# A change to a kernel

A Trainium2 kernel in Tile. Each change is traced through the code before it is run; then its result is given, and at the end why.

## The inputs

From the reference program:

~~~python
D_MODEL = 2048
BATCH = 1
SEQ = 256
DEPTH = 2
CHUNK = 64
Q_BLOCK = 128
N_MIXERS = 2
CONV_WIDTH = 31
N_HEADS = 16
QK_NOPE_DIM = 128
QK_ROPE_DIM = 64
V_HEAD_DIM = 128
Q_LORA_RANK = 512
KV_LORA_RANK = 512
D_FF = 4 * D_MODEL
ROPE_THETA = 10000.0
NORM_EPS = 1e-6
LN_EPS = 1e-5
N_CONV_LAYERS = (DEPTH + 1) // 2
N_MLA_LAYERS = DEPTH // 2
kernel_name = "hybrid_conformer_conv_mla_sqrelu_trunk"
_drawn_inputs = setup_inputs
def setup_inputs(seed: int = 0) -> dict:
    key = jax.random.key(seed)
    ks = iter(jax.random.split(key, 32))
    f32 = jnp.float32
    def dense(shape, fan_in):
        return jax.random.normal(next(ks), shape, f32) * (fan_in ** -0.5)
    def gain(shape):
        return 1.0 + 0.02 * jax.random.normal(next(ks), shape, f32)
    def bias(shape):
        return 0.02 * jax.random.normal(next(ks), shape, f32)
    Nc, Nm, D = N_CONV_LAYERS, N_MLA_LAYERS, D_MODEL
    x = jax.random.normal(next(ks), (BATCH, SEQ, D), f32)
    positions = jnp.broadcast_to(jnp.arange(SEQ, dtype=jnp.int32)[None, :], (BATCH, SEQ))
    return {
        "x": x,
        "positions": positions,
        "norm_mixer_g": gain((DEPTH, D)),
        "norm_mlp_g": gain((DEPTH, D)),
        "conv_w_pw1": dense((Nc, D, 2 * D), D),
        "conv_b_pw1": bias((Nc, 2 * D)),
        "conv_w_dw": dense((Nc, CONV_WIDTH, D), CONV_WIDTH),
        "conv_b_dw": bias((Nc, D)),
        "conv_ln_g": gain((Nc, D)),
        "conv_ln_b": bias((Nc, D)),
        "conv_w_pw2": dense((Nc, D, D), D),
        "conv_b_pw2": bias((Nc, D)),
        "mla_w_in": dense((Nm, D, Q_LORA_RANK + KV_LORA_RANK + QK_ROPE_DIM), D),
        "mla_q_norm_g": gain((Nm, Q_LORA_RANK)),
        "mla_kv_norm_g": gain((Nm, KV_LORA_RANK)),
        "mla_w_q_up": dense((Nm, Q_LORA_RANK, N_HEADS * (QK_NOPE_DIM + QK_ROPE_DIM)), Q_LORA_RANK),
        "mla_w_kv_up": dense((Nm, KV_LORA_RANK, N_HEADS * (QK_NOPE_DIM + V_HEAD_DIM)), KV_LORA_RANK),
        "mla_w_o": dense((Nm, N_HEADS * V_HEAD_DIM, D), N_HEADS * V_HEAD_DIM),
        "mlp_w1": dense((DEPTH, D, D_FF), D),
        "mlp_w2": dense((DEPTH, D_FF, D), D_FF),
        "final_norm_g": gain((D,)),
    }
def setup_inputs(seed=0):
    import zlib
    import numpy as np
    out = dict(_drawn_inputs(seed))
    spreads = {}
    factors = {'norm_mixer_g': 4.019,
     'conv_b_pw1': 4.105,
     'conv_ln_g': 3.94,
     'conv_ln_b': 4.626,
     'conv_b_pw2': 2.671,
     'mla_q_norm_g': 8.0,
     'mla_kv_norm_g': 8.0,
     'final_norm_g': 2.905}
    for name, (base, spread) in spreads.items():
        noise = np.random.default_rng([zlib.crc32(name.encode()), seed]).standard_normal(out[name].shape)
        drawn = base * np.exp(spread * noise) if base else spread * noise
        out[name] = __import__('jax').numpy.asarray(drawn.astype(out[name].dtype))
    for name, factor in factors.items():
        out[name] = (out[name] * factor).astype(out[name].dtype)
    return out
~~~

## The kernel

This version passes the check below. Parts that the changes do not touch are left out, as marked.

~~~python
import math
from contextlib import ExitStack
from fractions import Fraction
import concourse.bass as bass
import concourse.tile as tile
from concourse import mybir
from concourse._compat import with_exitstack
from concourse.masks import make_identity
F32 = mybir.dt.float32
F32R = mybir.dt.float32r
BF16 = mybir.dt.bfloat16
I32 = mybir.dt.int32
AF = mybir.ActivationFunctionType
ALU = mybir.AluOpType
AX = mybir.AxisListType
P = 128
D = 2048
KC = D // P
T = 2
S = T * P
FF = 4 * D
NB = 512
NNB = D // NB
W = 31
PAD = W - 1
H = 16
DN = 128
DR = 64
DV = 128
QR = 512
KR = 512
CHUNK = 64
PARTS = 4
PAD_CONST = 24
PAD_SMALL = 32
PAD_RIGHT = 48
PAD_KV = 8
PAD_O = 56
WB = 6
LOOK = WB // 2 - 1
LAST_PE = 22
SIDE = 2
# ... lines 43 to 57 stand in the diff
LN_EPS = 1e-5
SCALE = (DN + DR) ** -0.5
NEG = -1.0e30
TWO_PI = 2.0 * math.pi
def two_pi_parts(n, bits=6):
    rest = Fraction("6.283185307179586476925286766559005768394338798750")
    parts, lsb = [], Fraction(1, 8)
    for _ in range(n):
        q = (rest // lsb) * lsb
        parts.append(float(q))
        rest -= q
        lsb /= 1 << bits
    return parts
PI_PARTS = two_pi_parts(9)
@with_exitstack
def trunk_kernel(
    ctx: ExitStack,
    tc: tile.TileContext,
    x: bass.AP,
    positions: bass.AP,
    norm_mixer_g: bass.AP,
    norm_mlp_g: bass.AP,
    conv_w_pw1: bass.AP,
    conv_b_pw1: bass.AP,
    conv_w_dw: bass.AP,
    conv_b_dw: bass.AP,
    conv_ln_g: bass.AP,
    conv_ln_b: bass.AP,
    conv_w_pw2: bass.AP,
    conv_b_pw2: bass.AP,
    mla_w_in: bass.AP,
    mla_q_norm_g: bass.AP,
    mla_kv_norm_g: bass.AP,
    mla_w_q_up: bass.AP,
    mla_w_kv_up: bass.AP,
    mla_w_o: bass.AP,
    mlp_w1: bass.AP,
    mlp_w2: bass.AP,
    final_norm_g: bass.AP,
    inv_freq: bass.AP,
    out: bass.AP,
):
    nc = tc.nc
    PSUM = bass.MemoryType.PSUM
    const = ctx.enter_context(tc.tile_pool(name="const", bufs=1))
    main = ctx.enter_context(tc.tile_pool(name="main", bufs=1))
    wpool = ctx.enter_context(tc.tile_pool(name="wpool", bufs=2))
    small = ctx.enter_context(tc.tile_pool(name="small", bufs=2))
    psum, psum_cx = {}, [ExitStack()]
    def repool(name, **banks):
        psum_cx[0].close()
        psum_cx[0] = ExitStack()
        psum.clear()
        for kind, n in banks.items():
            psum[kind] = psum_cx[0].enter_context(tc.tile_pool(name=kind + name, bufs=n, space=PSUM, reuse_waits="tile"))
    ctx.callback(lambda: psum_cx[0].close())
    const.tile([P, PAD_CONST], F32, name="pad_const")
    small.tile([P, PAD_SMALL], F32, tag="pad_small", name="pad_small", bufs=1)
    edge = ctx.enter_context(tc.tile_pool(name="edge", bufs=1, side="right"))
# ... lines 117 to 119 left out
    def nm(s):
        uid[0] += 1
        return f"{s}_{uid[0]}"
    def acc_tile():
        return psum["acc"].tile([P, NB], F32, tag="acc", name=nm("acc"))
    def tr_tile():
        return psum["tr"].tile([P, NB], F32, tag="tr", name=nm("tr")) if "tr" in psum else acc_tile()
    def load(srcs, nj, pool=None):
        shape = [P, nj, sum(src.shape[-1] for src in srcs)]
        if pool is None:
            raw = wpool.tile(shape, F32, tag="raw", name=nm("raw"), bufs=3)
        else:
            raw = pool.tile(shape, F32, tag="more", name=nm("raw"), bufs=1)
        at = 0
# ... lines 134 to 137 left out
    def split_half(raw, h, eng):
        _, nj, cols = raw.shape
        js = slice(h * nj // 2, (h + 1) * nj // 2)
        hi = wpool.tile([P, nj // 2, cols], F32R, tag="hi", name=nm("hi"), bufs=WB)
        lo = wpool.tile([P, nj // 2, cols], F32R, tag="lo", name=nm("lo"), bufs=WB)
        nc.scalar.activation(hi, raw[:, js, :], AF.Copy)
        eng.tensor_tensor(lo, raw[:, js, :], hi.bitcast(F32), op=ALU.subtract)
# ... lines 145 to 147 left out
        parts = [split_half(raw, h, eng) for h in range(2)]
# ... lines 149 to 162 left out
    def hi_part(ps, hi, scale=1.0):
        nc.scalar.activation(hi, ps, AF.Copy, scale=scale)
    def lo_part(ps, hi, lo, scale=None):
        if scale is None:
            nc.vector.tensor_tensor(lo, ps, hi.bitcast(F32), op=ALU.subtract)
        else:
            nc.vector.scalar_tensor_tensor(
                out=lo, in0=ps, scalar=scale, in1=hi.bitcast(F32), op0=ALU.mult, op1=ALU.subtract
# ... lines 171 to 223 left out
    def stage_rows(pool, srcs, queue):
        stage = pool.tile([P, P], F32, tag="stage", name=nm("stage"), bufs=6)
        at = 0
# ... lines 227 to 235 left out
    n_vecs, n_vecs2 = (sum(r for _, r in v) for v in (vec_rows, vec_rows2))
# ... lines 237 to 243 left out
    def right_pool(name, bufs):
        xt_cx[0].close()
        xt_cx[0] = ExitStack()
        return xt_cx[0].enter_context(tc.tile_pool(name=name, bufs=bufs, side="right", reuse_waits="tile"))
    ctx.callback(lambda: xt_cx[0].close())
    def open_xt(name):
        pool = right_pool(name, 1)
        xt[:] = [
            pool.tile([P, KC // NNB, 2 * S], F32R, name=nm("xt")) for _ in range(NNB)
# ... lines 253 to 257 left out
    scratch = main.tile([P, NB], F32, name="scratch")
    xh_kt = lambda k, t: xh(k)[:, t * P : (t + 1) * P]
    xl_kt = lambda k, t: xl(k)[:, t * P : (t + 1) * P]
    def residual_stage(last, gain, r_scale=None):
        ssq = small.tile([P, T, NNB], F32, tag="ssq", name=nm("ssq")) if last else None
        def add(n, ps, t):
            sl = slice(n * NB, (n + 1) * NB)
# ... lines 265 to 267 left out
                nc.vector.scalar_tensor_tensor(
                    out=xs[:, t, sl], in0=ps[t], scalar=r_scale[:, t : t + 1], in1=xs[:, t, sl],
                    op0=ALU.mult, op1=ALU.add,
                )
        def prepare(n, only=None):
            sl = slice(n * NB, (n + 1) * NB)
            if last:
                if gain is not None:
                    for j in range(2):
                        to_T(xs, 4 * n + 2 * j, xh, xl, gain)
                for t in range(T) if only is None else [only]:
                    nc.scalar.activation(scratch, xs[:, t, sl], AF.Square, accum_out=ssq[:, t, n : n + 1])
        return ssq, add, prepare
    def product_A(w, k_lo, nk, hi, lo, add, prepare, blocks=range(NNB), due=(), finish=None, before=None):
        due = list(due)
        for n in blocks:
            ps = [acc_tile() for _ in range(T)]
            n_end = 3 if finish is not None and n == blocks[-1] else 0
            wjs = []
            def products(u, t):
                for j in range(4):
                    k = 4 * u + j
                    mm3(ps[t], hi(k, t), lo(k, t), *wjs[u](j), k == 0, k == nk - 1)
            for u in range(nk // 4):
                wjs.append(load_split([rows(w, k_lo + 4 * u, 4, n * NB, NB)], 4))
                if u < nk // 4 - n_end:
                    for j in range(4):
                        k = 4 * u + j
                        for t in range(T):
                            mm3(ps[t], hi(k, t), lo(k, t), *wjs[u](j), k == 0, k == nk - 1)
                while due:
                    prepare(due.pop(0))
                if u == 0 and n_end:
                    before()
            if n_end:
                for t in range(T):
                    for u in range(nk // 4 - n_end, nk // 4):
                        products(u, t)
                    add(n, ps, t)
                    prepare(n, t)
                    finish(t)
            else:
                for t in range(T):
                    add(n, ps, t)
                due.append(n)
        while due:
            prepare(due.pop(0))
    NPAIR = FF // P // PARTS // 2
    A11, A22, A12, S3, S1, S2, S4 = range(7)
    class Unit:
        def __init__(self, src, nj, chunks):
# ... lines 319 to 331 stand in the diff
            if len(raws) < len(units):
                unit = units[len(raws)]
# ... lines 334 to 339 stand in the diff
                return
            done[0] += 1
            unit, c = chunks[n]
            held = late[:]
            late.clear()
            more = unit.chunks[c].prep(raws[unit], parts.setdefault(unit, {}))
            if more is not None:
                late.append(more)
            for fn in held:
                fn()
            if c == unit.last_read:
                start(homes[unit])
        for home in (None, None, None, pool):
# ... lines 353 to 361 stand in the diff
                    late.pop(0)()
                for fn in todo[: 2 if n < len(chunks) - 1 else None]:
                    todo.remove(fn)
                    fn()
            chunk.run(parts[unit])
            if chunk.now is not None:
                chunk.now()
            todo += chunk.after
        while todo:
            todo.pop(0)()
# ... lines 372 to 378 stand in the diff
            return first_tiles.pop("f", None) or mp.tile([P, 8, P], F32, tag="W", name=nm("W"), bufs=1)
# ... lines 380 to 385 stand in the diff
                    def prep(raw, parts):
                        parts[h] = [a.rearrange("p a (j n) -> p (a j) n", n=P) for a in hi_lo(2)]
                        split_into(parts[h], raw[:, 8 * h : 8 * h + 8, :])
                    def run(parts):
                        if not ps:
                            ps.append(acc_tile())
                        wh, wl = parts.pop(h)
                        for j in range(8):
                            k = 8 * h + j
                            nc.tensor.matmul(ps[0], wh[:, j, :], xhl(k), start=k == 0, stop=False)
                            nc.tensor.matmul(ps[0][:, :S], wl[:, j, :], xh(k), start=False, stop=k == KC - 1)
                    def out():
                        if b == 0:
                            held["u"] = u_tile()
# ... lines 400 to 406 stand in the diff
            def add():
# ... lines 408 to 413 stand in the diff
                    held["f"] = f = f_tile()
                    nc.scalar.activation(f[:, 0:4, :].rearrange("p (b t) n -> p b (t n)", b=2), v, AF.Square)
                    held["src"], shape, tag, n = f[:, 1:8, :], [P, 7, P], "s", N_S
# ... lines 417 to 423 stand in the diff
                    f = held["f"]
                    nc.vector.tensor_tensor(
                        f[:, 4:6, :], f[:, 0:1, :].broadcast_to([P, 2, P]), f[:, 1:3, :], op=ALU.subtract
                    )
                    nc.vector.tensor_tensor(f[:, 6, :], f[:, 1, :], f[:, 5, :], op=ALU.subtract)
                    nc.vector.tensor_tensor(f[:, 7, :], f[:, 3, :], f[:, 6, :], op=ALU.subtract)
# ... lines 430 to 435 stand in the diff
            last_seven = max(sevens)
            last_plain = max(p for p in range(NPAIR) if p not in sevens)
            last = q == PARTS - 1
            if last and not made_stage:
# ... lines 440 to 449 stand in the diff
                    out=xs[:, t, sl], in0=src, scalar=r2[:, t : t + 1], in1=xs[:, t, sl], op0=ALU.mult, op1=ALU.add
                )
            def mm(name, sh, sl, mh, ml, stop):
                if name not in banks:
                    banks[name] = acc_tile()
                mm3(banks[name], sh, sl, mh, ml, name not in seen, stop)
                seen.add(name)
# ... lines 457 to 493 stand in the diff
                    for n in (nb, na):
                        for p, parts in kept:
                            for k in range(2):
                                plain(p, k, parts[k], n, t)
                        xs_add(n, banks[outs[t, n]], t)
                        prepare(n, t)
                    finish(nssq, t)
            def next_prepare():
                if pre:
                    fn, n = pre.pop(0)
                    fn(n)
            def plain_unit(p):
                def chunk(k):
                    def prep(raw, parts):
                        parts[k] = hi_lo(2)
                        split_into(parts[k], raw[:, k, :].rearrange("p (b n) -> p b n", b=2))
                    def run(parts):
                        if tail and p >= NPAIR - 3:
                            if k == 0:
                                kept.append((p, parts))
# ... lines 514 to 522 stand in the diff
                    if k == 1 and p == last_plain and not tail:
                        return Chunk(prep, run, now=end)
                    return Chunk(prep, run, after)
                return [chunk(k) for k in range(2)], 1
# ... lines 527 to 539 stand in the diff
                    parts["one"] = hi_lo(1)
                    nc.vector.tensor_tensor(
                        tt[0], x[0][:, 0:1, :].broadcast_to([P, 2, NB]), x[0][:, 1:3, :], op=ALU.add
                    )
                    split_into(parts["one"], x[0][:, 1:2, :])
                def two(raw, parts):
                    parts["two"] = hi_lo(2)
                    split_into(parts["two"], x[0][:, 2:4, :])
                def t13(raw, parts):
                    parts["t13"] = hi_lo(2)
                    split_into(parts["t13"], tt[0])
                    for i in range(2):
                        nc.vector.tensor_tensor(tt[0][:, i, :], tt[0][:, 0, :], x[0][:, 2 + i, :], op=ALU.add)
                def t24(raw, parts):
# ... lines 554 to 571 stand in the diff
                unit = Unit(rows(w2, 2 * (q * NPAIR + p), 2, na * NB, 2 * NB), 2, chunks)
                unit.last_read = last_read
                made.append(unit)
            return made
        with ExitStack() as cx:
            mp = cx.enter_context(tc.tile_pool(name=f"mp{layer}", bufs=1, reuse_waits="tile"))
            todo, chunks = [], []
            def norm():
                r = rms_rstd(ssq, NNB, D, "n")
                nc.vector.tensor_tensor(r2, r, r, op=ALU.mult)
            def put(unit, cs=None):
                chunks.extend((unit, c) for c in (range(len(unit.chunks)) if cs is None else cs))
            def ups(hs, q):
                end = norm if q == 0 else last_w1 if q == PARTS - 1 else None
                return [
                    unit for p in MADE[layer][q]
                    for unit in up_units(hs, q, p, [end] if p == MADE[layer][q][-1] and end is not None else [])
                ]
            hs, run = {}, ({}, set())
            for unit in ups(hs, 0):
                put(unit)
            for q in range(PARTS):
                now, hs = hs, {}
                more = ups(hs, q + 1) if q < PARTS - 1 else []
# ... lines 596 to 616 stand in the diff
                    if final:
# ... lines 618 to 624 stand in the diff
        cv2 = cx.enter_context(tc.tile_pool(name="cv2", bufs=2, reuse_waits="tile"))
        ln_g = vecs2[:, 0:KC]
        ln_b = vecs2[:, KC : 2 * KC]
        g_q = vecs2[:, 2 * KC : 2 * KC + QR // P]
        g_kv = vecs2[:, 2 * KC + QR // P :]
        NW = W * KC // 4
        w_dw = cv.tile([P, W * KC], F32, name="w_dw")
        vecs_rows = stage_rows(cv, vec_rows, nc.scalar)
        xn = cv.tile([P, T, D], F32, tag="tok", name="xn")
        b2 = cv.tile([P, D], F32, name="b2")
        cn = cv.tile([P, T, D], F32, tag="tok", name="cn")
        sh = cv.tile([P, KC, S], F32R, name="sh")
        sl_ = cv.tile([P, KC, S], F32R, name="sl_")
        stats = cv.tile([P, T, KC // 2, 6], F32, name="stats")
        UC = 2
        NU = UC * KC
        raws, wjs = {}, {}
        def conv_load(n):
            if n < NU:
                c, k = n // UC, n % UC * 8
                raws[n] = load(
                    [rows(conv_w_pw1[0], k, 8, c * P, P), rows(conv_w_pw1[0], k, 8, D + c * P, P)], 8
                )
            elif n < NU + KC // 2:
                raws[n] = load([rows(conv_w_pw2[0], 2 * (n - NU), 2, 0, 2 * NB)], 2)
        def conv_half(n, h):
            if n < NU + KC // 2:
                wjs[n, h] = split_half(raws[n], h, nc.gpsimd if 0 < n + h and (n, h) < (NU + 1, 1) else nc.vector)
        def conv_split(n):
            conv_half(n, 0)
            conv_half(n, 1)
        def conv_w(n, j):
            half = raws[n].shape[1] // 2
            hi, lo = wjs[n, j // half]
            return hi[:, j % half, :], lo[:, j % half, :]
        def conv_mm(c, k0, nk=4):
            for k in range(k0, k0 + nk):
                wh, wl = conv_w(UC * c + k // 8, k % 8)
                for b in range(2):
                    bs = slice(b * P, (b + 1) * P)
                    o = pss[c][b][:, :S]
                    nc.tensor.matmul(o, wh[:, bs], xh(k), start=k == 0, stop=False)
                    nc.tensor.matmul(o, wh[:, bs], xl(k), start=False, stop=False)
                    nc.tensor.matmul(o, wl[:, bs], xh(k), start=False, stop=k == KC - 1)
        pss, ubs, pcs, cas, cts, sides, left = {}, {}, {}, {}, {}, {}, {}
        rest = lambda c: LAST_REST[c - KC + 3] if c > KC - 4 else REST[min(c, 2)]
        n_side = lambda c: LAST_SIDE[c - KC + 3] if c > KC - 4 else SIDE
        tap = lambda c, w: w_dw[:, w * KC + c : w * KC + c + 1]
        def sum_tile():
            return psum["sum"].tile([P, NB], F32, tag="sum", name=nm("sum"))
        def ca_part(c):
# ... lines 676 to 678 left out
        def glu(c):
            ub = ubs[c] = cv2.tile([P, PAD + S], F32, tag="ub", name=nm("ub"), bufs=3)
            (nc.vector if c == KC - 1 else nc.gpsimd).memset(ub[:, 0:PAD], 0.0)
            sg = cv2.tile([P, S], F32, tag="sg", name=nm("sg"), bufs=1)
            va, ga = pss.pop(c)
# ... lines 684 to 688 left out
            else:
                vb = cv2.tile([P, S], F32, tag="vb", name=nm("vb"), bufs=1)
                nc.scalar.activation(vb, va[:, :S], AF.Identity, bias=b_pw1[:, c : c + 1])
                nc.gpsimd.tensor_tensor(ub[:, PAD:], vb, sg, op=ALU.mult)
        def product(c, w):
            pr = cv2.tile([P, S], F32, tag="tp", name=nm("tp"), bufs=sum(LAST_SIDE))
            nc.scalar.activation(pr, ubs[c][:, w : w + S], AF.Copy, scale=tap(c, w))
            return pr
        def diag(c, w):
            dg = cv2.tile([P, P], F32, tag="dg", name=nm("dg"), bufs=LAST_PE)
            nc.scalar.activation(dg, ident, AF.Copy, scale=tap(c, w))
# ... lines 700 to 706 left out
        def start_sum(c):
# ... lines 708 to 714 left out
            else:
                pcs[c] = acc_tile()[:, :S]
                o = sum_tile()[:, :S]
                last_sum.append(o)
# ... lines 719 to 722 left out
            left[c] = list(range(w + n, W))
            left[c].insert(min(JOIN, len(left[c]) - 1), None)
        def side_sum(c):
            ps = sides[c]
            step = 1
            while step < len(ps):
# ... lines 729 to 731 left out
        def dve_tap(c):
            w = left[c].pop(0)
# ... lines 734 to 743 left out
            if not left[c]:
                if c == KC - 1:
                    half = cv2.tile([P, S], F32, tag="half", name=nm("half"), bufs=1)
# ... lines 747 to 755 left out
        def dve_taps(c, fill):
            n, last = 0, turns.get("last")
            lead = 0 if c in (0, KC - 1) else LEAD
            while sum(len(v) for v in left.values()) > rest(c):
# ... lines 760 to 762 left out
                if ready[-1] == KC - 1 and len(left[KC - 1]) == 1 and len(ready) > 1:
                    ready.pop()
                k = next((k for k in ready[:2] if k != last), None)
                if fill and (k is None or n >= FILL_AT[c == KC - 1]):
                    fill.pop(0)()
# ... lines 768 to 773 left out
                last = turns["last"] = k
                n += 1
            while fill:
                fill.pop(0)()
# ... lines 778 to 786 left out
        def ln_stats(c):
            fill = []
            if c % 2 == 1:
                ct = cts[c // 2]
                for t in range(T):
                    fill.append(
                        lambda t=t: nc.vector.bn_stats(stats[:, t, c // 2, :], ct[:, t * S : (t + 1) * S])
                    )
                fill.append(lambda: nc.scalar.activation(
                    cn[:, :, (c - 1) * P : (c + 1) * P], ct.rearrange("p (t n) -> p t n", t=T), AF.Copy
# ... lines 797 to 801 left out
        for i in range(4):
            w_rows.append(cv.tile([P, P], F32, tag="stage", name=nm("stage"), bufs=6))
# ... lines 804 to 808 left out
        with tc.manual_schedule():
# ... lines 810 to 817 left out
            for n in range(NNB):
                nc.vector.bn_stats(xst[:, n, :], xs[:, 0, n * NB : (n + 1) * NB])
# ... lines 820 to 828 left out
            def norm0(n):
                for t in range(T):
                    nc.vector.tensor_scalar(
                        xn[:, t, n * NB : (n + 1) * NB], xs[:, t, n * NB : (n + 1) * NB],
# ... lines 833 to 845 left out
            pss[0] = [acc_tile() for _ in range(2)]
# ... lines 847 to 861 left out
            for c in range(1, KC + 1):
# ... lines 863 to 867 left out
                if c < KC:
                    pss[c] = [acc_tile() for _ in range(2)]
# ... lines 870 to 888 left out
                if c < KC:
                    conv_mm(c, 8)
                    if c > KC - 4:
                        dgs.extend(diag(KC - 1, w) for w in range(len(dgs), min(len(dgs) + 8, LAST_PE)))
# ... lines 893 to 908 left out
            ps2 = [[acc_tile() for _ in range(T)] for _ in range(2)]
            def ln_norm(jj):
                ks = slice(2 * jj * P, (2 * jj + 2) * P)
                for t in range(T):
                    nc.vector.tensor_scalar(
                        cn[:, t, ks], cn[:, t, ks], scalar1=mv[:, t, 0:1], scalar2=rl[:, t : t + 1],
                        op0=ALU.subtract, op1=ALU.mult,
                    )
            def ln_swish(jj):
# ... lines 918 to 932 left out
                nc.scalar.activation(sh[:, ks, :], sp, AF.Copy)
                nc.vector.tensor_tensor(sl_[:, ks, :], sp, sh[:, ks, :].bitcast(F32), op=ALU.subtract)
# ... lines 935 to 942 left out
            for m in range(NP):
# ... lines 944 to 947 left out
                for j in range(2):
                    k = 2 * m + j
                    wh, wl = conv_w(NU + m, j)
                    for b in range(2):
                        bs = slice(b * NB, (b + 1) * NB)
                        for t in range(T):
                            mm3(ps2[b][t], sh_kt(k, t), sl_kt(k, t), wh[:, bs], wl[:, bs], k == 0, k == KC - 1)
# ... lines 955 to 959 left out
                sl = slice(i * NB, (i + 1) * NB)
                nc.vector.tensor_tensor(xs[:, t, sl], xs[:, t, sl], b2[:, sl], op=ALU.add)
        ssq, add, prepare = residual_stage(True, g_mlp[0])
# ... lines 963 to 965 left out
        product_A(conv_w_pw2[0], 0, KC, sh_kt, sl_kt, add, prepare, range(2, NNB), range(2))
    HR = DR // 2
    with tc.tile_pool(name="rt", bufs=1, reuse_waits="tile") as rt:
# ... lines 969 to 982 left out
        def turns(dst, src, unit):
            nc.vector.tensor_scalar(
                dst, src, scalar1=1.0 / (TWO_PI * unit), scalar2=MAGIC, op0=ALU.mult, op1=ALU.add
            )
            nc.vector.tensor_scalar(dst, dst, scalar1=MAGIC, scalar2=unit, op0=ALU.subtract, op1=ALU.mult)
# ... lines 988 to 1018 left out
    with ExitStack() as cx:
        at = cx.enter_context(tc.tile_pool(name="at", bufs=1, reuse_waits="tile"))
        at2 = cx.enter_context(tc.tile_pool(name="at2", bufs=2, reuse_waits="tile"))
        def rope(dst, src, t, nh, eng):
# ... lines 1023 to 1025 left out
            m = [at2.tile([P, 4, HR], F32, tag=f"m{i}", name=nm("m"), bufs=1)[:, :nh, :] for i in range(4)]
# ... lines 1027 to 1030 left out
            eng.tensor_tensor(dst[:, :, 0:HR], m[0], m[1], op=ALU.subtract)
# ... lines 1032 to 1038 left out
        units, pieces = [], {}
        def unit(key, srcs, shape):
            pieces[key] = len(units)
            units.append((srcs, shape))
        for u in range(KC // 2):
            unit(("kv", u), [rows(mla_w_in[0], 2 * u, 2, QR, 2 * NKV)], [P, 2, 2 * NKV])
        for u in range(KC // 4):
            unit(("q", u), [rows(mla_w_in[0], 4 * u, 4, 0, QR)], [P, 4, QR])
        def kv_unit(g, i):
            unit(("kvu", g, i), [rows(mla_w_kv_up[0], 0, NJ, (g * HG + 2 * i) * (DN + DV), 2 * (DN + DV))],
                 [P, NJ, 2 * (DN + DV)])
        def q_units(g):
# ... lines 1051 to 1053 left out
            for u in (qn, qp) if g == 1 else (qp, qn):
                unit(*u)
# ... lines 1056 to 1064 left out
        for m in range(H // 2):
            unit(("o", m), [rows(mla_w_o[0], 2 * m, 2, 0, 2 * NB)], [P, 2, 2 * NB])
        raws, parts = {}, {}
        def u_load(n):
            if n < len(units):
                srcs, shape = units[n]
                raw = raws[n] = wpool.tile(shape, F32, tag="raw", name=nm("raw"), bufs=3)
                for i, src in enumerate(srcs):
# ... lines 1073 to 1076 left out
        def u_split(n, h):
            if n < len(units):
                parts[n, h] = split_half(raws[n], h, nc.vector)
        def w_at(key, j):
            n = pieces[key]
            half = units[n][1][1] // 2
            hi, lo = parts[n, j // half]
            return hi[:, j % half, :], lo[:, j % half, :]
        def start_unit(key, h):
            n = pieces[key]
            pending.append((n + LOOK, h))
        pending = []
        def prefetch(n=9):
            while pending and n > 0:
                n -= 1
                u, h = pending.pop(0)
# ... lines 1093 to 1111 left out
        nc.scalar.activation(kpB[DR:, :], mk[DR:, :], AF.Copy)
        for i in range(2):
            for j in range(HG):
                nc.scalar.activation(qpB[i][DR:, j, :], mq[DR:, :], AF.Copy)
# ... lines 1116 to 1177 left out
        def qp_piece(g, t):
# ... lines 1179 to 1186 left out
            nc.scalar.activation(qr, o.rearrange("p (h n) -> p h n", h=HG), AF.Copy)
# ... lines 1188 to 1190 left out
            later.append([4 if g == 0 else 3, lambda: qp_parts(qp, hl)])
# ... lines 1192 to 1200 left out
        def qp_parts(qp, hl):
            hi_part(qp, hl[:, :, 0, :])
            nc.gpsimd.tensor_tensor(hl[:, :, 1, :], qp, hl[:, :, 0, :].bitcast(F32), op=ALU.subtract)
        def qp_turn(g, m):
# ... lines 1205 to 1216 left out
            nc.scalar.activation(qpAs[g][:, hs, :], o, AF.Copy)
            nc.scalar.activation(qpB[g % 2][:DR, hs, :], o[:DR], AF.Copy)
# ... lines 1219 to 1250 left out
        def weights(h):
            pr, zs = prs[h], zss.pop(h)
# ... lines 1253 to 1256 left out
        def weights_turn(h):
            pr = prs.pop(h)
# ... lines 1259 to 1262 left out
            nc.scalar.activation(pT, pt[:, : 3 * P], AF.Copy)
        def values(h):
            g, i = divmod(h, HG)
            pT = pTs.pop(h)
# ... lines 1267 to 1275 left out
        def o_piece(k):
            m, j = divmod(k, 2)
            if k == 0:
                ps_o.extend([[acc_tile() for _ in range(T)] for _ in range(2)])
            start_unit(("o", m), j)
            wh, wl = w_at(("o", m), j)
            for b in range(2):
                bs = slice(b * NB, (b + 1) * NB)
                for t in range(T):
                    mm3(ps_o[b][t], oh_kt(k, t), ol_kt(k, t), wh[:, bs], wl[:, bs], k == 0, k == H - 1)
        with tc.manual_schedule():
# ... lines 1287 to 1293 left out
            ps = [[acc_tile() for _ in range(2)] for _ in range(T)]
            for k in range(KC):
# ... lines 1296 to 1298 left out
                if k in (4, 8):
                    due.pop(0)()
# ... lines 1301 to 1307 left out
            for t in range(T):
                for i in range(2):
                    nc.scalar.activation(
                        ckv[:, t, i * NKV : (i + 1) * NKV], ps[t][i][:, :NKV], AF.Copy, scale=r[:, t : t + 1]
                    )
            ps = [acc_tile() for _ in range(T)]
            for k in range(KC):
# ... lines 1315 to 1323 left out
                if k == 3:
                    normed(ckv, KR, sq)
                    kps = []
                    for t in range(T):
                        kp = at2.tile([P, 1, DR], F32, tag="kp", name=nm("kp"), bufs=1)
# ... lines 1329 to 1333 left out
                        kps.append(hhl.rearrange("p a b -> p (a b)").bitcast(F32))
# ... lines 1335 to 1338 left out
                if k == 13:
# ... lines 1340 to 1343 left out
                    nc.scalar.activation(kpA, pt[:, :S], AF.Copy)
                    nc.scalar.activation(kpB[:DR, :], pt[:DR, S:], AF.Copy)
            cq = at.tile([P, T, QR], F32, tag="cx", name="cq")
            for t in range(T):
                nc.scalar.activation(cq[:, t, :], ps[t], AF.Copy, scale=r[:, t : t + 1])
            sq = squares(cq, QR)
            gp.append(right_pool("gp", 2))
# ... lines 1351 to 1374 left out
            for g in range(NG):
                for i in range(HG):
                    h = g * HG + i
                    n = -(-len(work) // (HG - i))
                    todo, work = work[:n], work[n:]
                    scores(h)
                    piece(todo.pop(0))
                    prefetch(1)
                    piece(todo.pop(0))
# ... lines 1384 to 1391 left out
                    for w in todo:
# ... lines 1393 to 1407 left out
        ssq, add, prepare = residual_stage(True, g_mlp[1])
# ... lines 1409 to 1411 left out
        product_A(mla_w_o[0], 0, H, oh_kt, ol_kt, add, prepare, range(2, NNB), range(2))
# ... lines 1413 to 1417 left out
    def gained(t, n):
        sl = slice(n * NB, (n + 1) * NB)
        nc.vector.tensor_tensor(xs[:, t, sl], xs[:, t, sl], fin["g"][:, sl], op=ALU.mult)
    def finish(ssq, t):
# ... lines 1422 to 1426 left out
        nc.vector.scalar_tensor_tensor(
            out=part[t], in0=ssq[:, t, n : n + 1], scalar=1.0 / D, in1=part[t], op0=ALU.mult, op1=ALU.add
        )
        n = NNB - 2
        nc.vector.tensor_scalar(v, ssq[:, t, n : n + 1], scalar1=1.0 / D, scalar2=part[t], op0=ALU.mult, op1=ALU.add)
# ... lines 1432 to 1436 left out
        for n in range(NNB):
            ob = xs[:, t, n * NB : (n + 1) * NB]
            if n >= NNB // 2:
                nc.vector.scalar_tensor_tensor(
                    out=ob, in0=ob, scalar=y, in1=fin["g"][:, n * NB : (n + 1) * NB], op0=ALU.mult, op1=ALU.mult
                )
            else:
                nc.scalar.activation(ob, ob, AF.Copy, scale=y)
            nc.sync.dma_start(out[0, t * P : (t + 1) * P, n * NB : (n + 1) * NB], ob)
    part = []
    def before(ssq):
        for t in range(T):
# ... lines 1449 to 1451 left out
            part.append(m)
# ... lines 1453 to 1460 left out
def kernel(**inputs):
# ... lines 1462 to 1468 left out
    for name, a in given.items():
        arrays[f"in_{name}"] = a
        args.append(nc.dram_tensor(f"in_{name}", a.shape, mybir.dt.from_np(a.dtype), kind="ExternalInput").ap())
    args.append(nc.dram_tensor("out_0", (1, S, D), F32, kind="ExternalOutput").ap())
# ... lines 1473 to 1476 left out
~~~

## The check

Each version is built for the chip and then run in the instruction-level simulator with its race detector on. The run must end, and the outputs must be finite and agree with the reference within bounds. A version can fail by a data race, a semaphore race, a deadlock, NaN or inf, wrong values, a read of memory that it has not written, or a refusal by the build. The simulator fills memory that was never written with NaN and refuses most reads of bytes that still belong to an earlier tile. Tile gives a tile its slot at its first write; tiles of one tag take their slots in the order in which the code first writes them, while other ready work may be reordered; a deadlock over slots is found when the kernel is built.

## Change 1, to the kernel above

~~~diff
--- before.py
+++ after.py
@@ -43,15 +43,14 @@
 LAST_SIDE = (3, 6, 4)
 JOIN = 14
 LEAD = 7
-LOOK_UP = 5
 REST = (16, 18, 22)
 LAST_REST = (20, 17, 0)
 FILL_AT = (5, 15)
-MIX, MIX_ALL = (2, 1, 1, 2, 1, 1, 2), (2, 1, 1, 1, 1, 1, 1, 2)
-N_S, N_G = 7, 6
-SEVENS = tuple(((3, 4, 5, 6, 7),) * 3 + (last,) for last in ((0, 2, 4), (0, 2)))
-MADE = tuple(((0, 3, 1, 4, 2, 5, 6, 7),) * 3 + (last,) for last in ((0, 1, 2, 3, 5, 4, 6, 7), range(8)))
-LATE_G = ((6, 7), (5, 6, 7))
+ORDERS = "STSTSTOSTSTSTSTT", "TSTSTSTOSTSTSTST"
+N_S, N_G = 9, 2
+SEVENS = tuple(((0, 1, 3, 4, 5, 6, 7),) * 3 + (last,) for last in ((0, 2, 4), (0, 2)))
+MADE = tuple((range(8),) * 3 + (last,) for last in ((0, 1, 2, 3, 5, 4, 6, 7), range(8)))
+LATE_G = ((3, 5, 6, 7), (3, 4, 5, 6, 7))
 N_WARM = 14
 N_WARM_LN = (8, 26, 14)
 EPS = 1e-6
@@ -319,13 +318,13 @@
             self.src, self.nj, self.chunks = src, nj, chunks
     class Chunk:
         def __init__(self, prep, run, after=(), now=None):
-            self.prep, self.run, self.after, self.now, self.tight = prep, run, after, now, False
+            self.prep, self.run, self.after, self.now = prep, run, after, now
     def hi_lo(n):
         return [wpool.tile([P, n, NB], F32R, tag=c, name=nm(c), bufs=WB) for c in ("hi", "lo")]
     def split_into(parts, src):
         nc.scalar.activation(parts[0], src, AF.Copy)
         nc.vector.tensor_tensor(parts[1], src, parts[0].bitcast(F32), op=ALU.subtract)
-    def stream(chunks, todo, pool):
+    def stream(chunks, todo, blocked, pool):
         units = list(dict.fromkeys(unit for unit, _ in chunks))
         raws, parts, late, homes = {}, {}, [], {}
         def start(home):
@@ -334,6 +333,9 @@
                 homes[unit] = home
                 raws[unit] = load([unit.src], unit.nj, home)
         done = [0]
+        def next_step():
+            if todo and (todo[0] not in blocked or blocked[todo[0]]()):
+                todo.pop(0)()
         def prep():
             n = done[0]
             if n == len(chunks):
@@ -353,9 +355,9 @@
             start(home)
         for n, (unit, c) in enumerate(chunks):
             chunk = unit.chunks[c]
-            while done[0] < min(n + (LOOK_UP if chunk.tight else WB), len(chunks)):
-                if todo:
-                    todo.pop(0)()
+            while done[0] < min(n + WB, len(chunks)):
+                for _ in range(2 if len(todo) > 4 else 1):
+                    next_step()
                 prep()
             if done[0] == len(chunks):
                 while late:
@@ -372,7 +374,7 @@
     def mlp(layer, ssq, next_gain, finish=None, before=None, last_w1=None):
         w1, w2 = mlp_w1[layer], mlp_w2[layer]
         r2 = small.tile([P, T], F32, tag="r2", name=nm("r2"))
-        made_stage, pre, first_tiles = [], [], {}
+        made_stage, pre, first_tiles, blocked, n_s = [], [], {}, {}, [0]
         def u_tile():
             return first_tiles.pop("u", None) or mp.tile([P, 2, 2 * S], F32, tag="U", name=nm("U"), bufs=2)
         def f_tile():
@@ -380,6 +382,7 @@
         def up_units(hs, q, p, extra):
             sevens = SEVENS[layer][q]
             held = {}
+            large = p in sevens or (q == PARTS - 1 and p in LATE_G[layer])
             def up_unit(b):
                 ps = []
                 def chunk(h):
@@ -400,7 +403,7 @@
                         nc.scalar.activation(held["u"][:, b, :], ps[0], AF.Copy)
                     if h == 0:
                         return Chunk(prep, run)
-                    return Chunk(prep, run, [add, square, forms, part] + extra if b == 1 else [], now=out)
+                    return Chunk(prep, run, [add, lambda: None, square, forms, part] + extra if b == 1 else [], now=out)
                 unit = Unit(rows(w1, 0, KC, ((q * NPAIR + p) * 2 + b) * P, P), KC, [chunk(h) for h in range(2)])
                 unit.last_read = 1
                 return unit
@@ -408,6 +411,7 @@
                 v = held["u"][:, :, :S]
                 nc.vector.tensor_tensor(v, v, held["u"][:, :, S:], op=ALU.add)
             def square():
+                n_s[0] += large
                 v = held["u"][:, :, :S]
                 nc.scalar.activation(v, v, AF.Relu)
                 if p in sevens:
@@ -417,7 +421,7 @@
                 else:
                     nc.scalar.activation(v, v, AF.Square)
                     held["src"], shape = v, [P, 2, S]
-                    tag, n = ("s", N_S) if q == PARTS - 1 and p in LATE_G[layer] else ("g", N_G)
+                    tag, n = ("s", N_S) if large else ("g", N_G)
                 held["hl"] = [mp.tile(shape, F32R, tag=tag + c, name=nm(tag + c), bufs=n) for c in "hl"]
             def forms():
                 if p in sevens:
@@ -430,6 +434,8 @@
             def part():
                 hs[p] = held["hl"]
                 split_into(hs[p], held["src"])
+            if large:
+                blocked[square] = lambda: n_s[0] < N_S
             return [up_unit(b) for b in range(2)]
         def down_units(hs, q, n2, held, final):
             sevens = SEVENS[layer][q]
@@ -440,10 +446,11 @@
                 made_stage.append(residual_stage(True, next_gain, r2))
             nssq, _, prepare = made_stage[0] if last else (None, None, None)
             na, nb = 2 * n2, 2 * n2 + 1
+            ends = (1, nb), (1, na), (0, nb), (0, na)
             banks, seen = held
             outs = {(1, nb): "P2", (1, na): "Q3", (0, nb): "P4", (0, na): "Q0"}
             tail = last and n2 == NNB // 2 - 1 and finish is not None
-            kept = []
+            kept, kept_uv = [], []
             def xs_add(n, src, t):
                 sl = slice(n * NB, (n + 1) * NB)
                 nc.vector.scalar_tensor_tensor(
@@ -457,37 +464,30 @@
             def plain(p, k, part, n, t):
                 gh, gl = (a[:, k, t * P : (t + 1) * P] for a in hs[p])
                 bs = n - na
-                mm(outs[t, n], gh, gl, part[0][:, bs, :], part[1][:, bs, :], (final or (t, n) == (0, na)) and p == last_plain and k == 1)
+                mm(outs[t, n], gh, gl, part[0][:, bs, :], part[1][:, bs, :], (last or (t, n) == (0, na)) and p == last_plain and k == 1)
             def early():
-                while todo:
-                    todo.pop(0)()
-                s1, s5 = (a[:, i, :] for a in [u_tile()] for i in range(2))
-                uv = mp.tile([P, 2, NB], F32, tag="W", name=nm("W"), bufs=1)
-                u, v = uv[:, 0, :], uv[:, 1, :]
+                u, v = (kept_uv[0][:, i, :] for i in range(2))
                 def first():
-                    nc.scalar.activation(s1, banks["P1"], AF.Copy)
-                    nc.scalar.activation(s5, banks["Q5"], AF.Copy)
-                    nc.vector.tensor_tensor(u, s1, banks["Q6"], op=ALU.subtract)
+                    nc.vector.tensor_tensor(u, u, banks["Q6"], op=ALU.subtract)
                     nc.vector.tensor_tensor(v, u, banks["Q7"], op=ALU.subtract)
                 def second():
-                    xs_add(nb, s1, 1)
+                    xs_add(nb, banks["P1"], 1)
                     xs_add(nb, v, 0)
                 def third():
-                    nc.vector.tensor_tensor(u, s5, u, op=ALU.subtract)
-                    nc.vector.tensor_tensor(v, s5, v, op=ALU.subtract)
+                    nc.vector.tensor_tensor(u, banks["Q5"], u, op=ALU.subtract)
+                    nc.vector.tensor_tensor(v, banks["Q5"], v, op=ALU.subtract)
                 def fourth():
                     xs_add(na, u, 1)
                     xs_add(na, v, 0)
                 return [first, second, third, fourth]
             def end():
-                if not final:
+                if not last:
                     xs_add(na, banks.pop("Q0"), 0)
                     seen.remove("Q0")
                     return
                 for t, n in ((0, nb), (1, nb), (1, na), (0, na)):
                     xs_add(n, banks[outs[t, n]], t)
-                if last:
-                    pre.extend((prepare, n) for n in (na, nb))
+                pre.extend((prepare, n) for n in (na, nb))
             def finale():
                 before(nssq)
                 for t in range(T):
@@ -514,9 +514,8 @@
                             if p == last_plain and k == 1:
                                 finale()
                             return
-                        for t in range(T):
-                            for n in (na, nb):
-                                plain(p, k, parts[k], n, t)
+                        for t, n in ends:
+                            plain(p, k, parts[k], n, t)
                     after = []
                     if p == NPAIR - 2 and last and n2 == NNB // 2 - 1:
                         after = [next_prepare]
@@ -527,13 +526,29 @@
             def seven_unit(p):
                 x, tt = [], []
                 gh_gl = lambda f: (a[:, f, :] for a in hs[p])
+                closing = final and p == last_seven
                 def run(names):
                     def fn(parts):
                         for name, f, key, i in names:
                             part = parts[key]
                             mm(name, *gh_gl(f), part[0][:, i, :], part[1][:, i, :],
-                               final and p == last_seven and name in ("P1", "Q5", "Q6", "Q7"))
+                               closing and (not last or name in ("P1", "Q5", "Q6", "Q7")))
                     return fn
+                def close_one():
+                    kept_uv.append(mp.tile([P, 2, NB], F32, tag="W", name=nm("W"), bufs=1))
+                    nc.scalar.activation(kept_uv[0][:, 0, :], banks["P1"], AF.Copy)
+                def close_two():
+                    for t, n in ((1, nb), (1, na)):
+                        xs_add(n, banks[outs[t, n]], t)
+                def close_four():
+                    while todo and last:
+                        todo.pop(0)()
+                    first, *others = early()
+                    if not last:
+                        xs_add(nb, banks["P4"], 0)
+                    todo[:0] = [first, *others]
+                def leave():
+                    n_s[0] -= 1
                 def one(raw, parts):
                     x.append(raw.rearrange("p j (b n) -> p (j b) n", b=2))
                     tt.append(mp.tile([P, 2, NB], F32, tag="T", name=nm("T"), bufs=1))
@@ -554,18 +569,17 @@
                     parts["t24"] = hi_lo(2)
                     return lambda: split_into(parts["t24"], tt[0])
                 return [
-                    Chunk(one, run([("P1", A11, "one", 0)])),
-                    Chunk(two, run([("Q3", S4, "two", 0), ("P2", A12, "two", 1)])),
+                    Chunk(one, run([("P1", A11, "one", 0)]), now=close_one if closing else None),
+                    Chunk(
+                        two, run([("Q3", S4, "two", 0), ("P2", A12, "two", 1)]),
+                        now=close_two if closing and not last else None,
+                    ),
                     Chunk(t13, run([("Q5", S1, "t13", 0), ("Q7", S3, "t13", 1)])),
                     Chunk(
                         t24, run([("Q6", S2, "t24", 0), ("P4", A22, "t24", 1)]),
-                        now=todo_early if final and p == last_seven else None,
+                        now=(close_four if closing else leave if not last and n2 == q % 2 else None),
                     ),
                 ], 2
-            def todo_early():
-                first, *others = early()
-                first()
-                todo[:0] = others
             made = []
             for p in range(NPAIR):
                 chunks, last_read = seven_unit(p) if p in sevens else plain_unit(p)
@@ -596,21 +610,13 @@
                 for n2 in ((0, 1) if q % 2 else (1, 0)):
                     final = q == PARTS - 1 or n2 == 1 - q % 2
                     units = down_units(now, q, n2, run, final)
-                    order = SEVENS[layer][q]
-                    plain = [p for p in range(NPAIR) if p not in order]
+                    sevens = [p for p in SEVENS[layer][q]]
+                    plain = [p for p in range(NPAIR) if p not in sevens]
                     if more:
-                        halves = [(units[p], cs) for p in order for cs in ((0, 1), (2, 3))]
-                        mix = MIX if final else MIX_ALL
-                        for n in mix:
-                            put(more.pop(0))
-                            chunks[-1][0].chunks[1].tight = n == 1
-                            for unit, cs in halves[:n]:
-                                put(unit, cs)
-                            del halves[:n]
-                        for i, p in enumerate(plain):
-                            if i == 1 and final:
-                                put(more.pop(0))
-                            put(units[p])
+                        for c in ORDERS[not final]:
+                            put(more.pop(0) if c == "T" else units[(sevens if c == "S" else plain).pop(0)])
+                        if not final:
+                            assert not more and not sevens and not plain
                     else:
                         for unit in units:
                             put(unit)
@@ -618,7 +624,7 @@
                         run = ({}, set())
             with tc.manual_schedule():
                 first_tiles.update(u=u_tile(), f=f_tile())
-                stream(chunks, todo, mp)
+                stream(chunks, todo, blocked, mp)
             return made_stage[0][0], [lambda fn=fn, n=n: fn(n) for fn, n in pre]
     with ExitStack() as cx:
         cv = cx.enter_context(tc.tile_pool(name="cv", bufs=1, reuse_waits="tile"))
~~~

### Trace

1. Hunks in order.
 - Constants: `LOOK_UP`, `MIX`, `MIX_ALL` go and `ORDERS` comes. `N_S, N_G` go from 7, 6 to 9, 2. `SEVENS` for q=0..2 becomes seven of eight. `MADE` and `LATE_G` change.
 - `Chunk`: `tight` is dropped.
 - `stream`: takes `blocked`. `next_step` pops one or two items of `todo` per prep.
 - `mlp`: adds `blocked` and `n_s`.
 - `up_units`: `large` picks tag "s", a no-op enters the after-list, and `square` counts `n_s`.
 - `down_units`: `ends`, `kept_uv`, new stop flags. `early` reads PSUM directly. `end` depends on `last`.
 - `seven_unit`: `close_one`, `close_two`, `close_four` and `leave`; tile `uv` (tag "W", bufs=1) moves to `close_one`.
 - Ordering loop: one character per unit.
 - `stream` call: `blocked` is passed.

2. Space. An "s" tile [P,7,P] is 3584 B; both halves of 9 slots take 64512 B. A "g" tile [P,2,S] is 2048 B; both halves of 2 take 8192 B. The sum is 72704 B against 7·7168 + 6·4096 = 74752 B, so it shrinks. Plain large tiles still share the "s" slots, as late g tiles already did.

3. Do the order strings match their lists? "STSTSTOSTSTSTSTT" has 7 S, 8 T, 1 O; "TSTSTSTOSTSTSTST" has 8 T, 7 S, 1 O. `more` has 16 units. For q=0 the order is n2=1 (final, since `n2 == 1 - q % 2`) and then n2=0; q=1 goes 0, 1, again with the final pair first. Sixteen T are used, and the assert holds.

4. Stop flags and sums. For a final pair that is not last, O (p=2) precedes p=7, so `closing and not last` sets stop on every bank at its last matmul, and Q0 stops by `(t, n) == (0, na)`. `end` pops Q0 alone; P2 and Q3 go in `close_two`, P4 in `close_four`, and the other four results in `early`. For last, plain units come after `last_seven`, and `last` gives their stop. The algebra is unchanged: u=P1−Q6, v=u−Q7, then Q5−u, Q5−v. Each contribution enters once.

5. New operands. `nc.vector.tensor_tensor(u, u, banks["Q6"], ...)` has one PSUM input, as do `Q5 - u` and `xs_add(nb, banks["P1"], 1)`. The Trainium skill's PSUM page permits one PSUM tensor input per VectorE instruction, so these are legal.

6. PSUM banks. Seven named banks plus either Q0 or one up-projection tile make eight; O runs both its chunks with no T between. The bank count of the pool is set in lines left out. `close_two` and `close_four` release P2, Q3 and P4 before the following T T, so no new pressure is visible.

7. Does `blocked` keep "s" within 9? After q=0's ups n_s=7. In the final pair p0 and p1 of the next part take it to 9, p2 is plain, and p3's `square` waits at the head of `todo`. In the second pair S0's fourth chunk runs `leave`, giving 8, and p3 passes. Seven leaves per part (`n2 == q % 2`) return n_s to 7 once the new squares have run. The counter follows the slots.

8. Tag "W" has one slot and two users: `f_tile()` in `square` (live until `part`), and `uv`, now written in `close_one` and last read in `fourth`. Can a `square` of a seven fall between them? The old `early` emptied `todo` before it made `uv`; `close_one` does not, and `close_four` does so only `while todo and last`. The `blocked` test looks at n_s alone, not at "W".

9. Position of `close_one` in a final pair of q<3: the string has S at 0,2,4,7,9,11,13 and T at 1,3,5,8,10,12,14,15. The sevens are 0,1,3,4,5,6,7, so position 13 is p=7, `last_seven`. The sixth T, position 12, is p2b1 of part q+1. Its after-list [add, no-op, square, forms, part] enters `todo` directly before p7.

10. First trips, q=0 and q=1: the next part's p2 is not in `SEVENS[layer][q+1]`, so its `square` works on U and takes no f tile. p1's list entered at position 8, and the four chunks of position 9 drain its five steps (2,1,1,1). "W" is free at `close_one`, and p3b0 and p3b1 come after `close_four`. The suspicion closes for these parts.

11. q=2: the next part is q=3, with sevens (0,2,4) in layer 0 and (0,2) in layer 1. `MADE` starts 0,1,2 in both, so the sixth T is still p2b1, and p2 is now a seven. Counting: n_s is 7 for part 2; p0 makes 8; p1 is in neither sevens nor `LATE_G` ((3,5,6,7) or (3,4,5,6,7)), so it is not large. For p2 the test `n_s[0] < N_S` is 8 < 9, true, and does not hold it back.

12. Chunks of p7 in q=2, one prep each in the steady state:
 - "one": five items in `todo`, two steps: add and the no-op. Then run, and `close_one` writes `uv` into the only W slot.
 - "two": three items, one step: `square`. `held["f"] = f = f_tile()` and the ScalarE Square into f need the W slot, held by `uv`. (`first_tiles` gave its "f" to the first seven long before.)
 - "t13": `forms`, VectorE instructions reading f.
 - "t24": `part`; only then does `close_four` place first..fourth at the front of `todo`.

13. Can `uv` still be released? Its last readers are the VectorE instructions of `third` and `fourth`, issued after `forms`. `forms` needs f written by ScalarE; that write needs W free; W becomes free after `fourth`. All of this stands under `tc.manual_schedule()`, whose order is taken as the written one. In that order `fourth` stands behind `forms` on VectorE, so it cannot pass the stuck `forms`. The cycle closes: f waits for `uv`, `uv` for `fourth`, `fourth` for `forms`, `forms` for f.

14. At the last part: p2 and p4 finish their W use well before that part's `close_one`, and no ups of a next part exist. No second fault appears there.

15. Weighing: sums, bank use and the "s" counter hold. The single W slot is taken by `uv` in q=2 while p2 of part 3 still has its f tile to come, a cycle fixed by the written order in layer 0 already. The forecast is a deadlock over the W slot, found at build; the remaining doubt is how far the schedule may reorder VectorE work.

Verdict before the run: it deadlocks (chance of passing: 10 in 100).

### Result

The version deadlocked.

~~~text
DeadlockException: Deadlock detected!
Tile W_1319_8296 (needed by I-8297, InstActivation from kernel.py::419) is waiting for a slot of tag 'W' of pool 'mp0' (bufs=1); all of that tag's slots are held by W_1318_8293.
Tile raw_1326_8319 (needed by I-8320, InstDMACopy from kernel.py::134) is waiting for a slot of tag 'more' of pool 'mp0' (bufs=1); all of that tag's slots are held by raw_1292_8145.
If the tiles on a line above must be live at the same time, raise bufs= for their tag or give some of them another tag.
  line 1479, in kernel: with tile.TileContext(nc) as tc:
~~~

## Trying a fix

Steps 12 and 13 found it: W_1318_8293 is `uv` from `close_one`, W_1319_8296 the `f` that line 419's Square in `square` needs, both in mp0. The `more` line is likely a follow-on. The old `early` emptied `todo` before taking `uv`; `close_one` must.

~~~diff
--- before.py
+++ after.py
@@ -536,4 +536,6 @@
                     return fn
                 def close_one():
+                    while todo:
+                        todo.pop(0)()
                     kept_uv.append(mp.tile([P, 2, NB], F32, tag="W", name=nm("W"), bufs=1))
                     nc.scalar.activation(kept_uv[0][:, 0, :], banks["P1"], AF.Copy)
~~~

At q=2 the drain issues `square`, `forms` and `part` of p2 before `uv` is written; no up unit follows until `close_four` puts `first` to `fourth` in front. The drain skips `blocked`, but n_s is 8 there, so p2 takes the ninth slot; for q=0 and q=1, p2 is not large. No space is added. The remaining risk is a second deadlock in left-out pool sizes, or a race that the build failure hid. Chance of passing: 84 in 100.

The patched version passed the check.

The run confirms that draining `todo` in `close_one` clears the deadlock and that no hidden fault stops the check; the patched version was not run on a chip. The patch cures the fault for the check. It gives up the spacing of p2's `square`, `forms` and `part` between p7's chunks, also for q=0 and q=1, where p2 takes no "W" tile. Holding a seven's `square` through `blocked` until `fourth` is another place to mend.

## Why change 1 failed

The deciding rule, from the code and the message: the one slot of tag "W" is held until its tile's last reader, so work that claims the slot must not stand between that tile's first write and its last reader when that reader has to come after it. Here `fourth` is queued on VectorE behind `forms`, which needs the claimed tile. Before the change, `early` drained `todo` before it made `uv`, and its reads were placed ahead of any later `square`.

On a chip. The build stops while the instructions are being ordered, so no program exists and nothing reaches a chip.

The trace in hindsight. Step 12 decided it, with steps 8 and 11 supplying the single slot and the seven at p=2; these three hold. The recounted byte totals (72704 against 74752), the order strings (7 S, 8 T, 1 O) and n_s = 8 before p2's `square` stand. Step 6 rested on a bank count in left-out lines, and step 13 on taking the order under `tc.manual_schedule()` as written. The result settles step 15's doubt: reordering did not break the cycle. Step 4's words that in the last part plain units come after `last_seven` are too wide: the units run in order of p, so p1, and p3 in layer 0, come before it. The stop flags still hold, since `last_plain` is 7 and comes after. The trace named no second fault. The message's second line, over tag `more`, was a follow-on: the patch leaves that tag as it was, and the patched version passed.

To carry over. When a change moves the first write of a tile in a one-slot tag ahead of queued work that used to be drained first, list which queued steps also claim that tag, and check that the holder's last reader does not have to wait behind them, including in the part whose unit list differs.
